# A change to a kernel

A Trainium2 kernel in Tile. Each change is traced through the code before it is run; then its result is given, and at the end why.

## The inputs

From the reference program:

~~~python
D_MODEL = 1024
BATCH = 1
SEQ = 256
DEPTH = 2
GRID_W = 64
CTX_LEN = 256
N_MIXERS = 2
HEAD_DIM = 64
N_HEADS = D_MODEL // HEAD_DIM
DECAY_LORA = 64
AAA_LORA = 64
GATE_LORA = 128
CONV_W = 3
N_EXPERTS = 16
N_GROUPS = 4
EXPERTS_PER_GROUP = N_EXPERTS // N_GROUPS
TOP_K = 2
EXPERT_DIM = 512
N_RWKV = (DEPTH + N_MIXERS - 1) // N_MIXERS
N_SCONV = DEPTH // N_MIXERS
RMS_EPS = 1e-6
GN_EPS = 64e-5
L2_EPS = 1e-12
kernel_name = 'hybrid_rwkv7_shortconv_grouped_moe_prefix_dit'
_drawn_inputs = setup_inputs
def setup_inputs(seed: int = 0) -> dict:
    key = jax.random.key(seed)
    ks = iter(jax.random.split(key, 48))
    def nrm(shape, scale):
        return scale * jax.random.normal(next(ks), shape, jnp.float32)
    def uni(shape, lo, hi):
        return jax.random.uniform(next(ks), shape, jnp.float32, lo, hi)
    d, na, nb = D_MODEL, N_RWKV, N_SCONV
    inv = d ** -0.5
    return {
        'x': nrm((BATCH, SEQ, d), 1.0),
        'c': nrm((BATCH, d), 1.0),
        'ctx': nrm((BATCH, CTX_LEN, d), 1.0),
        'c_ctx': nrm((d,), 1.0),
        'ada_w': nrm((DEPTH, d, 6 * d), 0.5 * inv),
        'ada_b': nrm((DEPTH, 6 * d), 0.01),
        'norm_g': 1.0 + nrm((DEPTH, 2, d), 0.02),
        'rw_mu': uni((na, 6, d), 0.0, 1.0),
        'rw_w_rkv': nrm((na, 3, d, d), inv),
        'rw_w0': uni((na, 2, d), -6.0, -1.0),
        'rw_w1': nrm((na, 2, d, DECAY_LORA), inv),
        'rw_w2': nrm((na, 2, DECAY_LORA, d), 0.1 * DECAY_LORA ** -0.5),
        'rw_a0': nrm((na, 2, d), 0.1),
        'rw_a1': nrm((na, 2, d, AAA_LORA), inv),
        'rw_a2': nrm((na, 2, AAA_LORA, d), 0.5 * AAA_LORA ** -0.5),
        'rw_g1': nrm((na, d, GATE_LORA), inv),
        'rw_g2': nrm((na, GATE_LORA, d), GATE_LORA ** -0.5),
        'rw_k_k': 0.85 + nrm((na, d), 0.05),
        'rw_k_a': 1.0 + nrm((na, d), 0.05),
        'rw_r_k': nrm((na, N_HEADS, HEAD_DIM), 0.1),
        'rw_gn_w': 1.0 + nrm((na, d), 0.02),
        'rw_gn_b': nrm((na, d), 0.01),
        'rw_w_o': nrm((na, d, d), inv),
        'sc_w_in': nrm((nb, d, 3 * d), inv),
        'sc_conv': nrm((nb, CONV_W, d), CONV_W ** -0.5),
        'sc_w_out': nrm((nb, d, d), inv),
        'router_w': nrm((d, N_EXPERTS), inv),
        'router_b': nrm((N_EXPERTS,), 0.01),
        'moe_w_gate': nrm((DEPTH, N_EXPERTS, d, EXPERT_DIM), inv),
        'moe_w_up': nrm((DEPTH, N_EXPERTS, d, EXPERT_DIM), inv),
        'moe_w_down': nrm((DEPTH, N_EXPERTS, EXPERT_DIM, d), EXPERT_DIM ** -0.5),
        'final_g': 1.0 + nrm((d,), 0.02),
    }
def setup_inputs(seed=0):
    import zlib
    import numpy as np
    out = dict(_drawn_inputs(seed))
    spreads = {}
    factors = {'rw_w1': 8.0,
     'rw_w2': 4.591,
     'rw_r_k': 3.033,
     'rw_gn_w': 11.347,
     'rw_gn_b': 40.907,
     'final_g': 23.84}
    for name, (base, spread) in spreads.items():
        noise = np.random.default_rng([zlib.crc32(name.encode()), seed]).standard_normal(out[name].shape)
        drawn = base * np.exp(spread * noise) if base else spread * noise
        out[name] = __import__('jax').numpy.asarray(drawn.astype(out[name].dtype))
    for name, factor in factors.items():
        out[name] = (out[name] * factor).astype(out[name].dtype)
    return out
~~~

## The kernel

This version passes the check below. Parts that the changes do not touch are left out, as marked.

~~~python
import itertools
from contextlib import ExitStack
import numpy as np
import concourse.bass as bass
import concourse.tile as tile
from concourse import mybir
F32 = mybir.dt.float32
F32R = mybir.dt.float32r
AF = mybir.ActivationFunctionType
ALU = mybir.AluOpType
AX = mybir.AxisListType
PSUM = bass.MemoryType.PSUM
DRAM = bass.MemoryType.DRAM
D = 1024
T = 256
TC = 256
TT = T + TC
P = 128
# ... lines 19 to 78 left out
_CN = [("ident", 128), ("i2", 64), ("maskb", 128), ("unit", 2), ("maskg", 256), ("maskh", 64),
# ... lines 80 to 86 left out
def _constants():
# ... lines 88 to 90 left out
    def put(name, a):
        a = np.broadcast_to(np.asarray(a, np.float32).reshape(a.shape[0], -1), (P, dict(_CN)[name]))
# ... lines 93 to 98 left out
    put("unit", np.stack([p % 32 < 16, p % 32 >= 16], 1))
# ... lines 100 to 107 left out
    put("iota", np.broadcast_to(p[None], (P, P)))
    put("gidx", np.broadcast_to(4.0 - np.tile(np.arange(4), 2)[None], (P, 8)))
    put("eidx", np.broadcast_to(16.0 - np.tile(np.arange(16), 2)[None], (P, 32)))
    return c
class Kern:
    def __init__(self, tc, nc, io):
        self.tc, self.nc, self.io = tc, nc, io
    def split(self, hi, lo, src):
        self.nc.scalar.copy(hi, src)
# ... lines 117 to 124 left out
    def k(self, name, a=0, b=None):
        w = dict(_CN)[name]
        t, o = (self.cst, 0) if CO[name] < NC1 else (self.cst2, NC1)
        return t[:, CO[name] - o + a:CO[name] - o + (w if b is None else b)]
# ... lines 129 to 134 left out
        ring = self.ring if self.nw % (nb + ne) < nb else self.extra
# ... lines 136 to 138 left out
    def extra_ring(self, es, n, name):
        self.extra = es.enter_context(self.tc.tile_pool(name=name, bufs=n))
# ... lines 141 to 144 left out
    def ada(self, l, cg, into=None, ps=None):
        nc = self.nc
        ws = [self.wpiece(self.io["ada"][l, cg][:, 2048 * hf:2048 * hf + 2048], into and into[hf]) for hf in range(2)]
# ... lines 148 to 158 left out
        nc.vector.tensor_add(self.mod[l][:, cg * 4:cg * 4 + 4, :], t[:, :, 0:2],
                             self.v("ada_b", l * 48 + cg * 4, 4).unsqueeze(2).broadcast_to([P, 4, 2]))
    def adas(self, n):
        for _ in range(n):
            if self.todo:
                for _ in self.ada(*self.todo.pop(0)):
                    pass
                yield
    def rms_spread(self, ps, nt, pool, psum):
# ... lines 168 to 172 left out
        for t in range(nt):
            nc.tensor.transpose(pb[:, t * P:t * P + P], rs[:, 2 * t:2 * t + 1].broadcast_to([P, P]), self.k("ident"))
# ... lines 175 to 181 left out
    def setup(self, es):
        tc, nc, io = self.tc, self.nc, self.io
        self.nw, self.nextra, self.nring = 0, 0, 2
        self.keep = es.enter_context(tc.tile_pool(name="keep", bufs=1))
        self.ring = es.enter_context(tc.tile_pool(name="ring", bufs=2))
        self.small = es.enter_context(tc.tile_pool(name="small", bufs=1))
# ... lines 188 to 201 left out
    def rwkv_proj(self, right):
        tc, nc, io = self.tc, self.nc, self.io
        xsr = right.enter_context(tc.tile_pool(name="p1xr", bufs=1, side="right"))
        wsp = right.enter_context(tc.tile_pool(name="p1ws", bufs=2, side="right"))
        vop = right.enter_context(tc.tile_pool(name="p1vo", bufs=2, side="right"))
        psr = right.enter_context(tc.tile_pool(name="p1pr", bufs=2, side="right", space=PSUM))
        with ExitStack() as es:
            big = es.enter_context(tc.tile_pool(name="p1big", bufs=1))
            xsl = es.enter_context(tc.tile_pool(name="p1xl", bufs=1))
            tmp = es.enter_context(tc.tile_pool(name="p1tmp", bufs=2))
            psl = es.enter_context(tc.tile_pool(name="p1ps", bufs=2, space=PSUM))
            self.extra_ring(es, 2, "p1ring")
            ps2 = es.enter_context(tc.tile_pool(name="p1n", bufs=2, space=PSUM))
# ... lines 215 to 224 left out
                h = wsp.tile([P, *n], F32R, tag="wh", name="wh")
# ... lines 226 to 249 left out
            raw.append(self.wpiece(io["rk"][1, 0][:, 2048:]))
# ... lines 251 to 272 left out
            def columns(half):
                c = slice(4 * half, 4 * half + 4)
                made = []
                for which, (a, b, h, k) in zip((1, 0), cols):
                    i = nc.vector.scalar_tensor_tensor(a[:, c], self.mod[0][:, 8 + 4 * half:12 + 4 * half, which], 1.0,
                                                   self.v("norm_g", 4 * half, 4), op0=ALU.add, op1=ALU.mult)
                    made.append(i)
# ... lines 280 to 296 left out
            def mixing_k(out, fb):
# ... lines 298 to 301 left out
                hi = nc.scalar.copy(out[0][:, fb], x1[:, fb])
                eng = nc.gpsimd if fb % 2 and fb > GP else nc.vector
                return hi, eng.tensor_sub(out[1][:, fb], x1[:, fb], out[0][:, fb].bitcast(F32))
            def behind(instructions):
                es = ExitStack()
                for i in instructions:
                    es.enter_context(tc.issue_after(i.ins))
                return es
            def mixing(which, n, out, where, start=None):
# ... lines 311 to 316 left out
                for fb in range(NB):
# ... lines 318 to 322 left out
                    nc.scalar.copy(out[0][:, fb], t)
# ... lines 324 to 327 left out
            def advance(n):
                for _ in range(n):
                    while todo and next(todo[0], 0) == 0:
                        todo.pop(0)
            def drain(gen):
                for _ in gen:
# ... lines 334 to 337 left out
            def defer(*gens):
# ... lines 339 to 341 left out
                for g in gens:
                    if next(g, 0) != 0:
                        pend.append(g)
# ... lines 345 to 347 left out
            def proj_fm(x, wi, n, done, steps, begun=()):
# ... lines 349 to 354 left out
                for i in range(0, len(begun), 2):
# ... lines 356 to 358 left out
                    ready.append(wsplit(self.wpiece(piece(i // 2 + 2))))
# ... lines 360 to 369 left out
            def k_done(fb, pt):
                kt = tmp.tile([P, TT], F32, tag="ko", name="ko", bufs=3)
                nc.scalar.copy(kt, pt)
# ... lines 373 to 385 left out
                nc.scalar.copy(rx, rn.unsqueeze(2).broadcast_to([P, 8, 64]))
# ... lines 387 to 394 left out
            def r_done(fb, pt):
                rt = tmp.tile([P, TT], F32, tag="ko", name="ro", bufs=3)[:, :T]
                nc.scalar.copy(rt, pt)
# ... lines 398 to 400 left out
            def prepare(which, n, where, start=None):
                mix[which] = []
                g = mixing(which, n, mix[which], where, start)
                todo.append(g)
                return g
            def lora(which, j, n, func, dst):
# ... lines 407 to 418 left out
                for d in range(2):
                    hi, lo = slice(64 * d, 64 * d + 64), slice(64 - 64 * d, 128 - 64 * d)
                    nc.scalar.copy(dst[d][hi], t[hi])
# ... lines 422 to 444 left out
                gate = [i for fb in range(4) for i in mixing_k(mix[1], fb)][-4:]
            if not GW:
                split = [wsplit(raw[0], 2)]
            if GN:
                with behind(i if CI < 2 else gate[:CN]):
                    for fb in range(4, NB):
                        neighbours(fb)
            gate = gate if CI == 2 else [i for fb in range(4) for i in mixing_k(mix[1], fb)][-4:]
            with behind(gate):
                begin(0)
                next(ada[1])
                split.append(wsplit(raw[1]))
                begin(1)
                next(ada[3])
                for fb in range(4, NB):
                    premix(fb)
                    if fb == FA:
                        next(ada[1], 0)
                next(ada[3], 0)
                columns(1)
            late = [i for fb in range(4, NB) for i in mixing_k(mix[1], fb)][-4:]
            gate = late if GA else gate
            g = prepare(3, TT, ("L1", "L0"), modulate)
            proj_fm(mix[1], 1, TT, k_done, 1, begun)
            drain(g)
            drain(self.adas(PH1[0]))
            g = prepare(0, T, ("R0",))
            advance(3)
            lora(3, 0, TT, AF.Tanh, self.tw)
            drain(g)
            drain(self.adas(PH1[1]))
            g = [prepare(5, T, ("R1",)), prepare(4, TT, ("L0", "L1"))]
            proj_fm(mix[0], 0, T, r_done, 2)
            drain(g[0])
            drain(self.adas(PH1[2]))
            lora(5, 2, T, AF.Sigmoid, self.sg)
            drain(g[1])
            drain(self.adas(PH1[3]))
            g = prepare(2, TT, ("R0", "R1"))
            advance(4)
            lora(4, 1, TT, AF.Copy, self.ta)
            drain(g)
            drain(self.adas(PH1[4]))
        def project_v():
            xh, xl = mix[2]
            for half in range(2):
                for q in range(2):
                    wh, wl = wsplit(self.wpiece(io["wv"][half][:, 2048 * q:2048 * q + 2048]), WV)
                    wh = wh.rearrange("p (k m) -> p k m", k=NB)
                    wl = wl.rearrange("p (k m) -> p k m", k=NB)
                    for tt in range(4):
                        pt = psr.tile([P, 512], F32, tag="proj", name="vps")[:, :256]
                        for kc in range(NB):
                            s = slice(tt * P, tt * P + P)
                            self.mm3(pt, (xh[:, kc, s], xl[:, kc, s]), (wh[:, kc], wl[:, kc]),
                                     kc == 0, kc == NB - 1)
                        vt = vop.tile([P, 256], F32, tag="vo", name="vo")
                        nc.vector.tensor_copy(vt, pt)
                        o = half * 512 + q * 256
                        nc.sync.dma_start(self.v_d[tt * P:tt * P + P, o:o + 256], vt)
                        yield
        return project_v()
    def rwkv_wkv(self, project_v, right, h, outer):
        tc, nc, io = self.tc, self.nc, self.io
        with ExitStack() as es:
            kw = dict(reuse_waits="tile")
            early = es.enter_context(ExitStack())
            two = early.enter_context(tc.tile_pool(name="p2two", bufs=2, **kw))
# ... lines 513 to 519 stand in the diff
                    (eng or nc.gpsimd).memset(t, fill)
                return t
            def sets(pool, n):
                return {k: [[static([P, 4, w], f"{k}{n}{d}{w}", None, pool) for w in (64, P)] for d in range(2)]
                        for k in (("rd", "gq", "hk") if n < 2 else ("rd", "hk"))}
            al_bd = static([P, NCH, P], "al_bd")
            be_bd = static([P, 4, P], "be_bd")
            ka_bd = static([P, 4, P], "ka_bd")
            b_bd = [static([P, NCH, P], f"b_bd{d}", eng=nc.vector) for d in range(2)]
            at_bd = [static([P, NCH, P], f"at_bd{d}", None) for d in range(2)]
            maps = [sets(st, 0)]
# ... lines 531 to 537 stand in the diff
            kah = st.tile([P, NB], F32, name="kah")
            kai = st.tile([P, NB], F32, name="kai")
            nc.vector.tensor_scalar_mul(kah, self.v("k_a", 0, 8), 0.5)
            nc.vector.tensor_scalar(kai, kah, -1.0, 1.0, op0=ALU.mult, op1=ALU.add)
            wah = st.tile([P, 32], F32, name="wah")
            nc.vector.tensor_scalar_mul(wah, self.v("w0", 0, 32), 0.5)
            def halves(fn):
                for h in range(2):
                    fn(h, slice(64 * h, 64 * h + 64))
            def c64(t):
                return t.rearrange("p (c t) -> p c t", t=64)
            def pcopy(out, in_):
                nc.gpsimd.tensor_scalar_mul(out, in_, 1.0)
            class Pair:
                pass
            def load(fb):
                q = Pair()
                q.fb = fb
                q.fs = fs = slice(fb * P, fb * P + P)
                q.kt = two.tile([P, TT], F32, tag="kt", name="kt", bufs=1)
                nc.sync.dma_start(q.kt, self.k_d[fb])
                q.kk = two.tile([P, TT], F32, tag="kkh", name="kkh", bufs=1)
                nc.sync.dma_start(q.kk, self.kk_d[fb])
                l2 = two.tile([P, 4 * P], F32, tag="l2", name="l2", bufs=1)
                nc.sync.dma_start(l2, io["lora2"][fb][:, :4 * P])
                q.l2 = [two.tile([P, 4 * P], F32R, tag=f"l2{i}", name=f"l2{i}", bufs=1) for i in range(2)]
                nc.scalar.copy(q.l2[0], l2)
                (nc.vector if fb in L2E else nc.gpsimd).tensor_sub(q.l2[1], l2, q.l2[0].bitcast(F32))
                q.rt = two.tile([P, T], F32, tag="rt", name="rt", bufs=1)
                nc.sync.dma_start(q.rt, self.r_d[fb])
                q.ea = [None] * 2
                q.yg = h[:, fb, :]
                q.b = [b_bd[2 * (fb % 2) + d] for d in range(2)]
                q.at = [at_bd[2 * (fb % 2) + d] for d in range(2)]
                q.rd, q.hk, q.gq = maps[fb % 3]["rd"], maps[fb % 3]["hk"], maps[fb % 2]["gq"]
                return q
            def load_late(q):
                fb, fs = q.fb, q.fs
                q.vt = two2.tile([P, 2, P], F32, tag="vt", name="vt", bufs=2)
                nc.sync.dma_start(q.vt, self.v_d[TC:TT, fs].rearrange("(a p) f -> p a f", p=P))
                q.g2 = two2.tile([P, P], F32, tag="g2", name="g2", bufs=2)
                nc.sync.dma_start(q.g2, io["lora2"][fb][:, 4 * P:])
                q.vbd = v_bd[fb % 2]
                halves(lambda h, hs: nc.sync.dma_start(
                    q.vbd[hs, :, hs], self.v_d[:, fb * P + 64 * h:fb * P + 64 * h + 64]
                    .rearrange("(c s) f -> s c f", s=64)))
            def first(q, d):
                fb, o = q.fb, -1 if d else 1
                wp = pp.tile([P, 512], F32, tag="ada", name="wp")
                for i in range(2):
                    nc.tensor.matmul(wp, q.l2[i][:, d * P:d * P + P], self.tw[d], start=i == 0, stop=i == 1)
                ap_ = pp.tile([P, 512], F32, tag="ada", name="ap_")
                for i in range(2):
                    nc.tensor.matmul(ap_, q.l2[i][:, (2 + d) * P:(3 + d) * P], self.ta[d], start=i == 0, stop=i == 1)
                ws = el.tile([P, TT], F32, tag="ws", name="ws")
                nc.scalar.activation(ws, wp, AF.Tanh, bias=wah[:, 8 * d + fb:8 * d + fb + 1], scale=0.5)
                at = el.tile([P, TT], F32, tag="at", name="at", bufs=2)
                nc.scalar.activation(at, ap_, AF.Tanh, bias=wah[:, 16 + 8 * d + fb:16 + 8 * d + fb + 1], scale=0.5)
                yield
                if O2:
                    nc.scalar.activation(ws, ws, AF.Identity, bias=self.k("one2", 0, 1))
                else:
                    nc.vector.tensor_scalar_add(ws, ws, 1.0)
                ls = c64(el.tile([P, TT], F32, tag="ls", name="ls", bufs=2))
                nc.vector.tensor_tensor_scan(out=ls.rearrange("p c t -> p (c t)")[:, ::o],
                                             data0=rst.rearrange("p c t -> p (c t)"), data1=ws[:, ::o],
                                             initial=0.0, op0=ALU.mult, op1=ALU.add)
# ... lines 605 to 613 left out
            def second(q, d):
# ... lines 615 to 621 left out
                if d == 0:
# ... lines 623 to 625 left out
                        q.kdsum = two2.tile([P, T], F32, tag="kdl", name="kdl", bufs=1)
                    q.apl = two.tile([P, 2, NCH, 64], F32, tag="apl", name="apl")
                    pcopy(q.kdsum, kd[:, TC:])
                else:
                    nc.gpsimd.tensor_add(q.kdsum, q.kdsum, kd[:, TC:])
                    nc.vector.scalar_tensor_tensor(q.kdsum, q.kdsum, self.v("r_k", fb), q.rt,
                                                   op0=ALU.mult, op1=ALU.mult)
                yield
                q.bk = bk = el.tile([P, 2 * TT], F32, tag="bk", name="bk").rearrange("p (c a t) -> p c a t", a=2, t=64)
                nc.vector.scalar_tensor_tensor(at, at, 1.0, q.kk, op0=ALU.add, op1=ALU.mult)
                nc.vector.scalar_tensor_tensor(bk[:, :, 0, ::o], c64(at), 0.5, ex, op0=ALU.mult, op1=ALU.mult)
                (nc.gpsimd if OK else nc.vector).tensor_mul(bk[:, :, 1, :], c64(kd), ex)
                halves(lambda h, hs: nc.scalar.copy(be_bd[hs, :, hs], bk[hs, 4:, 0, :]))
                halves(lambda h, hs: nc.scalar.copy(ka_bd[hs, :, hs], bk[hs, 4:, 1, :]))
                rdc, rdl = q.rd[d]
                i2b = self.k("i2").unsqueeze(1).broadcast_to([P, 4, 64])
                nc.gpsimd.tensor_mul(rdc, i2b, tot[:, 0:4].broadcast_to([P, 4, 64]))
                nc.gpsimd.tensor_mul(rdl[:, :, 0:64], i2b, tot[:, 4:8].broadcast_to([P, 4, 64]))
                (nc.gpsimd if OL else nc.vector).tensor_mul(rdl[:, :, 64:], c64(q.rt), incl[:, 4:8])
                yield
            def pre(q, d):
                bt = el.tile([P, 4, P], F32, tag="ws", name="bt")
                nc.gpsimd.tensor_mul(bt, q.bk[:, :4].rearrange("p c a t -> p c (a t)"),
                                     q.ea[d][4][:, 0:4].broadcast_to([P, 4, P]))
                mb = self.k("maskb", 64 * d, 64 * d + 64).unsqueeze(1).broadcast_to([P, 4, 64])
                for g in range(2):
                    w = 64 if g == 0 else P
                    cs = slice(4 * g, 4 * g + 4)
                    pab = pq_.tile([P, 4, P], F32, tag="q", name="pab")
                    for j in range(4):
                        nc.tensor.matmul(pab[:, j], al_bd[:, 4 * g + j],
                                         q.bk[:, 4 * g + j].rearrange("p a t -> p (a t)"), start=True, stop=True)
                    nc.scalar.copy(q.apl[:, d, cs, :], pab[:, :, 0:64])
                    if OB >> g & 1:
                        bt_ = el.tile([P, 4, 64], F32, tag="bm", name="bm")
                        nc.scalar.copy(bt_, pab[:, :, 64:])
                        halves(lambda h, hs: nc.gpsimd.tensor_mul(q.b[d][hs, cs, hs], bt_[hs], mb[hs]))
                    else:
                        halves(lambda h, hs: nc.vector.tensor_mul(q.b[d][hs, cs, hs], pab[hs, :, 64:], mb[hs]))
                    yield
                    pat = pq_.tile([P, 4, P], F32, tag="q", name="pat")
                    for j in range(4):
                        nc.tensor.transpose(pat[:, j], al_bd[:, 4 * g + j], self.k("ident"))
                    nc.scalar.copy(q.at[d][:, cs], pat)
                    yield
                    if g == 0:
                        pq = pq_.tile([P, 4, P], F32, tag="q", name="pq")
                        for j in range(4):
                            nc.tensor.transpose(pq[:, j], bt[:, j], self.k("ident"))
                        for i, dst in enumerate((q.gq[d][0], q.hk[d][0])):
                            halves(lambda h, hs: nc.scalar.copy(dst[hs], pq[64 * i:64 * i + 64, :, hs]))
                        yield
                        continue
                    for dst, stat, mk in ((q.gq[d][1], be_bd, "maskg"), (q.hk[d][1], ka_bd, "maskh")):
                        pq = pq_.tile([P, 4, P], F32, tag="q", name="pq")
                        for j in range(4):
                            nc.tensor.matmul(pq[:, j], stat[:, j], q.rd[d][1][:, j], start=True, stop=True)
                        if mk == "maskh":
                            nc.scalar.copy(dst[:, :, :64], pq[:, :, :64])
                            mq = self.k("maskh") if d else self.k("maskg", 64, P)
                            nc.vector.tensor_mul(dst[:, :, 64:], pq[:, :, 64:], mq.unsqueeze(1).broadcast_to([P, 4, 64]))
                        else:
                            mq = self.k("maskg", P * d, P * d + P)
                            nc.vector.tensor_mul(dst, pq, mq.unsqueeze(1).broadcast_to([P, 4, P]))
                        yield
            def inverse(q):
                for b in range(4):
# ... lines 693 to 702 stand in the diff
                for kk in range(31):
                    m, n = kk // 2 + 1, 31 - kk
                    u = el.tile([P, 144], F32, tag="lv", name="lv")
                    u = u[:, :m * n].rearrange("p (c i) -> p c i", i=n)
                    nc.vector.tensor_mul(u, a_l[:, kk:kk + 1, kk + 1:].broadcast_to([P, m, n]),
                                         t_l[:, 0:m, kk:kk + 1].broadcast_to([P, m, n]))
                    nc.vector.tensor_sub(t_l[:, 0:m, kk + 1:], t_l[:, 0:m, kk + 1:], u)
                    yield
                nc.vector.transpose(out=t_d.rearrange("p u j -> p j u"), in_=t_l)
                yield
            def solve(q, d):
                for b in range(4):
                    qs = slice(32 * b, 32 * b + 32)
                    nc.scalar.copy(d_bd[qs, :, qs].rearrange("p c (m a) -> p c m a", a=2),
                                   t_d.rearrange("p (a u) m -> p u m a", a=2)[qs, 8 * d:8 * d + 8])
                for h in range(2):
                    hs = slice(64 * h + 32, 64 * h + 64)
                    (nc.scalar.copy if OE else nc.vector.tensor_copy)(ao_bd[hs, :, 64 * h:64 * h + 32], q.apl[hs, d, :, 0:32])
                def product(g, stat, rhs, js=range(4), pq=None, stop=True):
                    w = 64 if g == 0 else P
                    new = pq is None
                    if new:
                        pq = pq_.tile([P, 4, P], F32, tag="q", name="pq")[:, :, :w]
                    for j in js:
                        nc.tensor.matmul(pq[:, j], stat[:, 4 * g + j], rhs[:, j], start=new and (stop or j == 0),
                                         stop=stop, skip_group_check=not stop or not new)
                    return pq
                y0, u, py = [None] * 2, [None] * 2, [None] * 2
                tk = el.tile([P, TT], F32, tag="kd", name="kd")
                tb = el.tile([P, 2 * TT], F32, tag="bk", name="bk")
                for g in range(2):
                    w = 64 if g == 0 else P
                    y0[g] = (tk, tb)[g][:, :4 * w].rearrange("p (j w) -> p j w", w=w)
                    py[g] = product(g, d_bd, q.gq[d][g], stop=not O6 >> g & 1)
                    nc.scalar.copy(y0[g], py[g])
                    yield
                for g in range(2):
                    w = 64 if g == 0 else P
                    u[g] = (tk, tb)[g][:, 4 * w:8 * w].rearrange("p (j w) -> p j w", w=w)
                    nc.scalar.activation(u[g], product(g, ao_bd, y0[g]), AF.Copy, scale=-1.0 if O6 >> g & 1 else 1.0)
                    yield
                for g in range(2):
                    if O6 >> g & 1:
                        nc.scalar.copy(y0[g], product(g, d_bd, u[g], pq=py[g]))
                    else:
                        nc.vector.tensor_sub(y0[g], y0[g], product(g, d_bd, u[g]))
                    yield
                for g in range(2):
                    j0, j1 = ((1 - d, 4 - d), (0, 4))[g]
                    nc.vector.tensor_sub(q.rd[d][g][:, j0:j1], q.rd[d][g][:, j0:j1],
                                         product(g, q.at[d], y0[g], range(j0, j1))[:, j0:j1])
                    yield
                    nc.vector.tensor_sub(q.hk[d][g], q.hk[d][g], product(g, q.b[d], y0[g]))
                    yield
            def chain(q):
                q.yt = yt = two2.tile([P, 2, P], F32, tag="yt", name="yt", bufs=1)
                po = [[None] * NCH for _ in range(2)]
                def where(i, d):
                    return i // 4, (3 - i % 4 if d else i % 4)
                def hpart(i, d):
                    g, j = where(i, d)
                    m = 64 if g == 0 else P
                    po[d][i] = pc.tile([P, 512], F32, tag="pc", name="po")[:m, :P]
                    nc.tensor.matmul(po[d][i], q.hk[d][g][:, j], q.vbd[:, 4 * g + j], start=True, stop=i == 0)
                for i in range(NCH):
                    for d in range(2):
                        g, j = where(i, d)
# ... lines 770 to 773 left out
                        if i < NCH - 1:
                            sn = s_bd[d][(i + 1) % 2]
                            nc.vector.tensor_copy(sn[0:64, 0:64], p[0:64, 0:64])
                            nc.scalar.copy(sn[64:, 64:], p[0:64, 64:])
                        if g == 1:
                            y = yt[64 * (j % 2):64 * (j % 2) + 64, j // 2, :]
                            if i < 6:
                                nc.scalar.copy(y, p[64:, :])
# ... lines 782 to 784 left out
            def finish(q):
# ... lines 786 to 794 left out
                nc.gpsimd.tensor_mul(bv, bv, bn.unsqueeze(2).broadcast_to([P, 4, 64]))
# ... lines 796 to 800 left out
                nc.vector.tensor_sub(y4, y4, mean.unsqueeze(2).broadcast_to([P, 4, 64]))
# ... lines 802 to 805 left out
                nc.vector.tensor_mul(y4, y4, mean.unsqueeze(2).broadcast_to([P, 4, 64]))
# ... lines 807 to 820 left out
                    yield from g
            def late(n, gen):
                for _ in range(n):
                    yield
                yield from gen
            def drive(*gw):
                gens = [[g, w, 0.0] for g, w in gw if g is not None]
                while gens:
                    x = min(gens, key=lambda x: x[2])
                    try:
                        next(x[0])
                        x[2] += 1.0 / x[1]
                    except StopIteration:
                        gens.remove(x)
            def urgent(gen, n):
                done = object()
                while True:
                    with tc.high_priority(n):
                        if next(gen, done) is done:
                            return
                    yield
            def both(q):
                yield from second(q, 0)
                yield from first(q, 1)
                yield from pre(q, 0)
                yield from second(q, 1)
                yield from pre(q, 1)
            cur = load(0)
            drive((project_v, 16), (adas(PV), PV), (seq(first(cur, 0), both(cur), inverse(cur)), 57))
            right.close()
            two2 = es.enter_context(tc.tile_pool(name="p2two2", bufs=2, side="right", **kw))
            st3 = es.enter_context(tc.tile_pool(name="p2st3", bufs=1, side="right", **kw))
            solving = es.enter_context(ExitStack())
            st2 = solving.enter_context(tc.tile_pool(name="p2st2", bufs=1, side="right", **kw))
            pc = es.enter_context(tc.tile_pool(name="p2pc", bufs=2, space=PSUM, **kw))
            b_bd += [static([P, NCH, P], f"b_bd{2 + d}", 0.0, st2) for d in range(2)]
            at_bd += [static([P, NCH, P], f"at_bd{2 + d}", None, st2) for d in range(2)]
            maps += [sets(st3, 1), sets(st2, 2)]
            nxt = load(1)
            d_bd = static([P, NCH, P], "d_bd", 0.0, st2, nc.vector)
            ao_bd = static([P, NCH, P], "ao_bd", 0.0, st2, nc.vector)
            if not VB:
                v_bd = [static([P, NCH, P], f"v_bd{i}", 0.0, st3) for i in range(2)]
                s_bd = [[static([P, P], f"s_bd{d}{i}", 0.0, st3) for i in range(2)] for d in range(2)]
            if not VB:
                load_late(cur)
            for i, _ in enumerate(seq(first(nxt, 0), both(nxt))):
                if VB and i == VB:
                    v_bd = [static([P, NCH, P], f"v_bd{i}", 0.0, st3) for i in range(2)]
                    s_bd = [[static([P, P], f"s_bd{d}{i}", 0.0, st3) for i in range(2)] for d in range(2)]
                    load_late(cur)
            prev = None
            for fb in range(NB):
                inv = inverse(nxt) if nxt else iter(())
                half = itertools.islice(inv, SPLIT)
                nn = load(fb + 2) if fb + 2 < NB else None
                drive((seq(solve(cur, 0), solve(cur, 1)), 20), (half, SPLIT),
                      (finish(prev) if prev else None, 3), (adas(ADA1[fb]), ADA1[fb]),
                      (late(LATE if fb else LATE0, first(nn, 0)) if nn else None, (LATE if fb else LATE0) + 2))
                if nxt:
                    load_late(nxt)
                    drive((chain(cur), 16), (inv, 33 - SPLIT), (both(nn) if nn else None, 22),
                          (adas(ADA2[fb]), ADA2[fb]))
                prev, cur, nxt = cur, nxt, nn
            early.close()
            solving.close()
            self.open_post(outer)
            ro = Routing(self, 0, h, pc, "pc")
            ro.begin()
            yh, yl = [t.rearrange("p t f -> p (t f)").rearrange("p (f t) -> p f t", t=T) for t in ro.h2t]
            acc = [pq_.tile([P, 2, T], F32, tag="q", name="oacc") for _ in range(4)]
            prev.yg = ro.pool.tile([P, T], F32, name="yg7", bufs=1)
            def project(kc, src):
                self.split(yh[:, kc], yl[:, kc], src)
                if kc == NB - 2:
                    nc.sync.dma_start(h, io["x"].rearrange("p (f t) -> p f t", f=NB)[:, :, TC:])
                wh, wl = self.wnext(NB)
                for fo in range(NB):
                    pt = acc[fo // 2][:, fo % 2]
                    for i, (w, y) in enumerate(((wh, yh), (wh, yl), (wl, yh))):
                        nc.tensor.matmul(pt, w[:, fo], y[:, kc], start=kc + fo % 2 + i == 0,
                                         stop=kc == NB - 1 and i == 2, skip_group_check=True)
                    yield
            drive((urgent(seq(chain(prev), finish(prev)), 200), 19),
                  (seq(*[project(kc, h[:, kc]) for kc in range(NB - 1)]), 7 * NB),
                  (adas(ADA2[NB - 1]), ADA2[NB - 1]))
            assert not self.todo
            for fo, _ in enumerate(project(NB - 1, prev.yg)):
                self.residual(0, 2, fo, h, acc[fo // 2][:, fo % 2])
                ro.block(fo - 1)
            self.ahead(4)
            ro.block(NB - 1)
        return ro
    def sources(self):
        io = self.io
        def pieces(*tiles):
            for src in tiles:
                for q in range(src.shape[-1] // 2048):
                    yield src[:, 2048 * q:2048 * q + 2048]
        def experts(l):
            for e in range(E + 1):
                if e < E:
                    yield from pieces(io["wg"][l, e], io["wu"][l, e])
                if e:
                    yield from pieces(io["wd"][l, e - 1])
        yield from pieces(*[io["wo"][i] for i in range(NB // 2)])
        yield from experts(0)
        for i in (2, 3, 4, 5, 0, 1):
            yield from pieces(io["sc_in"][i])
        yield from pieces(io["sc_out"][0], io["sc_out"][1])
        yield from experts(1)
    def ahead(self, n):
        while len(self.ready) < n:
            if not self.loaded:
                src = next(self.src, None)
                if src is None:
                    return
                t = self.wpiece(src)
                self.loaded += [t[:, :1024], t[:, 1024:]]
            w = self.loaded.pop(0)
            h = self.ws.tile([P, 1024], F32R, tag="wh", name="wh")
            l = self.ws.tile([P, 1024], F32R, tag="wl", name="wl")
            self.nc.scalar.copy(h, w)
            self.nsplit += 1
            eng = self.nc.gpsimd if self.nsplit % self.pool_share == 0 else self.nc.vector
            eng.tensor_sub(l, w, h.bitcast(F32))
            self.ready.append((h, l))
    def wnext(self, k):
        self.ahead(1)
        w = self.ready.pop(0)
        self.ahead(AHEAD)
        return [x.rearrange("p (k n) -> p k n", k=k) for x in w]
    def fill(self, *groups):
        pt = self.ps.tile([P, 512], F32, tag="m", name="fillps")
        self.open = []
        for i, g in enumerate(groups):
            a = self.ada(*g, ps=pt[:, P * i:P * i + P])
            next(a)
            next(a)
            self.open.append(a)
    def filled(self):
        for a in self.open:
            next(a, None)
        self.open = []
    def dense(self, act, n, done, first=1, before=None):
        fo = 0
        while fo < NB:
            ws = [self.wnext(NB) for _ in range(1 if fo else first)]
            pts = [self.ps.tile([P, 512], F32, tag="m", name="dps")[:, :n] for _ in ws]
# ... lines 970 to 980 left out
    def square(self, pool, h, fb, acc, dve=True):
        sq = acc[:, fb] if fb < 2 else pool.tile([P, T], F32, tag="sq", name="sq", bufs=4)
        self.nc.scalar.activation(sq, h[:, fb], AF.Square)
        if 1 < fb < NB - 1:
            eng = self.nc.vector if dve and fb % 2 == 0 else self.nc.gpsimd
            eng.tensor_add(acc[:, fb % 2], acc[:, fb % 2], sq)
        return sq
    def inv_rms(self, pool, acc, last, touch=None):
        nc = self.nc
        pr = self.ps.tile([P, 512], F32, tag="m", name="rmsps")
        for t in range(2):
            for i, sq in enumerate((acc[:, 1], acc[:, 0], last)):
# ... lines 993 to 1004 left out
    def touch(self, func, after, scale=1.0):
        self.nc.scalar.activation(self.small.tile([P, 1], F32, tag="touch", name="touch"), after[:, 0:1], func,
                                  scale=scale)
    def spread(self, pool, rs):
        pb = self.ps.tile([P, 512], F32, tag="m", name="rmspb")[:, :T]
        for t in range(2):
            self.nc.tensor.transpose(pb[:, t * P:t * P + P], rs[:, 2 * t:2 * t + 1].broadcast_to([P, P]),
# ... lines 1012 to 1015 left out
        self.nc.scalar.copy(sb, pb)
        return sb
    def open_post(self, es):
        tc, nc, io = self.tc, self.nc, self.io
        post = es.enter_context(tc.tile_pool(name="post", bufs=1))
        self.extra_ring(es, NRING, "moring")
        self.ws = es.enter_context(tc.tile_pool(name="ws", bufs=WSB))
# ... lines 1023 to 1028 left out
    def run(self, stop=None):
        tc, nc, io = self.tc, self.nc, self.io
        with ExitStack() as es:
            self.setup(es)
            dr = es.enter_context(tc.tile_pool(name="dr", bufs=1, space=DRAM))
# ... lines 1034 to 1038 left out
            with ExitStack() as e2:
                mid = e2.enter_context(tc.tile_pool(name="mid", bufs=1, side="right"))
                self.tw, self.ta = [[mid.tile([P, TT], F32R, name=f"{n}{d}") for d in range(2)] for n in ("tw", "ta")]
                self.sg = mid.tile([P, T], F32, name="sg")
                self.ps_ada = e2.enter_context(tc.tile_pool(name="psada", bufs=2, space=PSUM))
                right = e2.enter_context(ExitStack())
# ... lines 1045 to 1049 left out
            self.ps = es.enter_context(tc.tile_pool(name="ps", bufs=2, space=PSUM))
            self.moe(0, h, ro, lambda step: self.conv(h, step))
            self.moe(1, h, self.ro, lambda step: self.final(h, step))
    def final(self, h, step):
        tc, nc = self.tc, self.nc
        with self.tc.tile_pool(name="fin", bufs=2) as pool:
            hn = pool.tile([P, NB, T], F32, name="hn", bufs=1)
            acc = pool.tile([P, 4, T], F32, name="acc2", bufs=1)
            pr = self.ps.tile([P, 512], F32, tag="m", name="rmsps")
            for fb in range(NB):
# ... lines 1060 to 1063 left out
                sq = pool.tile([P, T], F32, tag="sq", name="sq", bufs=4) if b else acc[:, a]
                nc.scalar.activation(sq, h[:, fb], AF.Square)
                if b:
                    add = (nc.vector if a == 3 else nc.gpsimd).tensor_add(acc[:, a], acc[:, a], sq)
                    if a == 2:
                        added = add
                    for t in range(2):
                        nc.tensor.matmul(pr[:, 2 * t:2 * t + 2], acc[:, a, t * P:t * P + P], self.k("one2"),
# ... lines 1072 to 1081 left out
            for i in range(4):
                f = slice(2 * i, 2 * i + 2)
                nc.vector.tensor_mul(hn[:, f], h[:, f], pb.unsqueeze(1).broadcast_to([P, 2, T]))
                (nc.sync, nc.scalar)[i % 2].dma_start(out[:, f], hn[:, f])
    def conv(self, h, step):
        tc, nc, io = self.tc, self.nc, self.io
        n = T + 2
        with ExitStack() as es:
            narrow, self.ps = self.ps, Turns(self.ps, es.enter_context(tc.tile_pool(name="cvps", bufs=2, space=PSUM)))
            self.fill(*FILL[1])
            self.ro = ro = Routing(self, 1, h, self.ps, "m")
            pool = es.enter_context(tc.tile_pool(name="cv", bufs=2))
            one = es.enter_context(tc.tile_pool(name="cv1", bufs=1))
# ... lines 1095 to 1098 left out
            acc = one.tile([P, 2, T], F32, name="acc1")
            a, b = self.mod_cols(1, 0, 2, 0, "l1")
            bb = b.unsqueeze(2).broadcast_to([P, NB, 2])
# ... lines 1102 to 1112 left out
            for fb in range(NB):
                last = self.square(pool, h, fb, acc, SQ & 1)
# ... lines 1115 to 1117 left out
            def norm():
                pb.append(self.spread(pool, self.inv_rms(pool, acc, last)))
# ... lines 1120 to 1157 left out
    def first_max(self, pool, oh, val, n, idx, tag):
# ... lines 1159 to 1163 left out
        nc.vector.tensor_tensor(out=o3, in0=v3, in1=m.unsqueeze(2).broadcast_to([P, 2, n]), op=ALU.is_equal)
        nc.vector.tensor_mul(oh, oh, idx)
        nc.vector.tensor_reduce(m, o3, axis=AX.X, op=ALU.max)
        nc.vector.tensor_tensor(out=o3, in0=idx.rearrange("p (t n) -> p t n", n=n),
                                in1=m.unsqueeze(2).broadcast_to([P, 2, n]), op=ALU.is_equal)
    def route_groups(self, ro, pool):
# ... lines 1170 to 1181 left out
        nc.vector.tensor_add(sel.rearrange("p (t e) -> p t e", t=2), s3,
                             self.v("rb", 0, 16).unsqueeze(1).broadcast_to([P, 2, 16]))
# ... lines 1184 to 1200 left out
    def route_experts(self, pool, s, sel, gh):
# ... lines 1202 to 1208 left out
        nc.vector.tensor_mul(m4, sel.rearrange("p (g e) -> p g e", e=4), gh.unsqueeze(2).broadcast_to([P, 8, 4]))
        nc.vector.tensor_add(m4, m4, low.unsqueeze(2).broadcast_to([P, 8, 4]))
# ... lines 1211 to 1221 left out
        nc.vector.tensor_mul(c3, c3, den.unsqueeze(2).broadcast_to([P, 2, 16]))
# ... lines 1223 to 1233 left out
    def moe(self, l, h, ro, then):
        tc, nc, io = self.tc, self.nc, self.io
        with ExitStack() as outer:
            psa = outer.enter_context(tc.tile_pool(name="mopa", bufs=1, space=PSUM))
            es = outer.enter_context(ExitStack())
            one, h2t = ro.one, ro.h2t
            es.push(ro.outer)
            psy = es.enter_context(tc.tile_pool(name="mopy", bufs=2, space=PSUM))
# ... lines 1242 to 1248 left out
            pool = es.enter_context(tc.tile_pool(name="mo", bufs=2))
            acc = [t[:, f] for t in [psa.tile([P, NB // 2, T], F32, name=f"acc{i}") for i in range(2)]
# ... lines 1251 to 1262 left out
            def gates(g, i, grp, tag=""):
# ... lines 1264 to 1270 left out
                nc.scalar.copy(st, pt[:, :T])
# ... lines 1272 to 1274 left out
            def scatter(yh, yl, st, first, last, blocks=range(NB)):
# ... lines 1276 to 1278 left out
                for fb, i in order:
                    nc.tensor.matmul(acc[fb], (yh, yl)[i][:, fb * P:fb * P + P], st,
                                     start=first and fb % 2 + i == 0, stop=last and i == 1, skip_group_check=True)
            def gather(g0, both=False):
# ... lines 1283 to 1308 left out
                gx.append((g, xe))
# ... lines 1310 to 1345 left out
            for _ in gather(0, True):
# ... lines 1347 to 1351 left out
            def rest():
                with tc.If(over > P):
                    for grp in range(4):
# ... lines 1355 to 1367 left out
                        for j in range(4):
                            e = 4 * grp + j
                            outs = []
                            for name in ("wg", "wu"):
# ... lines 1372 to 1376 left out
                                outs.append(pt)
# ... lines 1378 to 1384 left out
                            for hf in range(2):
# ... lines 1386 to 1391 left out
                                nc.scalar.copy(yo, pt)
                                for f in range(4):
                                    nc.tensor.matmul(acc[hf * 4 + f], yo[:, f * P:f * P + P], st.bitcast(F32),
                                                     start=False, stop=True, skip_group_check=True)
            out = mid = more = None
            for e in range(E + 1):
# ... lines 1398 to 1421 left out
                if mid is not None:
                    if e % 4 == 1:
                        y = [psy.tile([P, 512], F32, tag="y", name="y") for _ in range(2)]
# ... lines 1425 to 1430 left out
            then(lambda fb: self.residual(l, 5, fb, h, acc[fb]))
class Turns:
    def __init__(self, *pools):
        self.pools, self.n = pools, 0
    def tile(self, *a, **kw):
        self.n += 1
        return self.pools[self.n % 2].tile(*a, **kw)
class Routing:
    def __init__(self, kern, l, h, ps, tag):
        self.kern, self.l, self.h, self.ps, self.tag = kern, l, h, ps, tag
        nc = kern.nc
        self.outer, self.es = ExitStack(), ExitStack()
        self.one = self.outer.enter_context(kern.tc.tile_pool(name=f"mo1{l}", bufs=1))
        self.h2t = [self.one.tile([P, 2, D], F32R, name=f"h2t{i}") for i in range(2)]
        pool = self.pool = self.es.enter_context(kern.tc.tile_pool(name=f"ro{l}", bufs=2))
# ... lines 1446 to 1450 left out
        self.acc = pool.tile([P, 2, T], F32, name="acc3", bufs=1)
    def begin(self):
        nc, kern, rwb = self.kern.nc, self.kern, self.rwb
        self.a, self.b = kern.mod_cols(self.l, 24, 2 * self.l + 1, 0, f"m{self.l}")
        if IDD:
            (nc.scalar, nc.gpsimd, nc.sync)[IDD - 1].dma_start(
                self.idrw[:, :, :P], kern.io["cst"][:, CO["ident"]:CO["ident"] + P].unsqueeze(1).broadcast_to([P, NB, P]))
        else:
            nc.gpsimd.tensor_scalar_mul(self.idrw[:, :, :P], kern.k("ident").unsqueeze(1).broadcast_to([P, NB, P]), 1.0)
        nc.vector.tensor_mul(self.idrw[:, :, P:], kern.rw, self.a.unsqueeze(2).broadcast_to([P, NB, E]))
        nc.vector.tensor_mul(rwb, kern.rw, self.b.unsqueeze(2).broadcast_to([P, NB, E]))
# ... lines 1462 to 1464 left out
    def tile(self, name):
        return self.ps.tile([P, 512], F32, tag=self.tag, name=name)
    def block(self, fb):
# ... lines 1468 to 1473 left out
        self.last = kern.square(self.pool, self.h, fb, self.acc)
# ... lines 1475 to 1478 left out
        nc.scalar.copy(self.ht[:, :, fb], pt[:, :, :P])
    def norm(self, pool):
        self.rs = self.kern.inv_rms(pool, self.acc, self.last, AF.Sigmoid)
# ... lines 1482 to 1496 left out
def host_inputs(inp):
# ... lines 1498 to 1512 left out
    vec = np.concatenate([z.reshape(-1, P).T for z in cols]
                         + [np.broadcast_to(f["router_b"][None], (P, E))], 1)
# ... lines 1515 to 1556 left out
~~~

## The check

Each version is built for the chip and then run in the instruction-level simulator with its race detector on. The run must end, and the outputs must be finite and agree with the reference within bounds. A version can fail by a data race, a semaphore race, a deadlock, NaN or inf, wrong values, a read of memory that it has not written, or a refusal by the build. The simulator fills memory that was never written with NaN and refuses most reads of bytes that still belong to an earlier tile. Tile gives a tile its slot at its first write; tiles of one tag take their slots in the order in which the code first writes them, while other ready work may be reordered; a deadlock over slots is found when the kernel is built. The race detector takes semaphore waits and drains, with what follows from them, as order. Queue order serves between TensorE's matmuls and transposes, except in the row-tile case below; on another engine it does not order a compute instruction's write after an earlier compute instruction's read, whatever the distance. It also counts as data races, when nothing orders them, two engines on one PSUM bank and 32-partition quadrant, reads included; two matmuls from different row tiles of one tiling mode into one bank and quadrant; and two Pool instructions in which different Q7 cores both read or both write the same 16 partitions, the cores being counted from each operand's start partition. A wait on an engine's compute instruction covers its earlier compute instructions. Most reads of SBUF or PSUM bytes last written under another tensor's name are refused, padding included.

## Change 1, to the kernel above

~~~diff
--- before.py
+++ after.py
@@ -513,7 +513,8 @@
             el = early.enter_context(tc.tile_pool(name="p2el", bufs=1, **kw))
             st = early.enter_context(tc.tile_pool(name="p2st", bufs=1, **kw))
             pp = self.ps_ada
-            pq_ = es.enter_context(tc.tile_pool(name="p2pq", bufs=4, space=PSUM, **kw))
+            pq_ = es.enter_context(tc.tile_pool(name="p2pq", bufs=3, space=PSUM, **kw))
+            pst = es.enter_context(tc.tile_pool(name="p2pt", bufs=1, space=PSUM, **kw))
             def static(shape, name, fill=0.0, pool=None, eng=None):
                 t = (pool or st).tile(shape, F32, name=name)
                 if fill is not None:
@@ -531,7 +532,11 @@
             peb = [static([P, NCH, 65], f"peb{d}", 1.0) for d in range(2)]
             a_d = static([P, 16, 32], "a_d", None)
             a_l = static([P, 32, 32], "a_l", None)
-            t_l = static([P, 16, 32], "t_l", None)
+            t_l = static([P, 16, 32], "t_l", None, pst)
+            t_0 = static([P, 16, 32], "t_0")
+            for a in range(2):
+                nc.gpsimd.tensor_scalar_mul(t_0.rearrange("p m r -> p (m r)")[:, a:a + 511:34],
+                                            self.k("unit", a, a + 1).broadcast_to([P, 16]), 1.0)
             t_d = static([P, 32, 16], "t_d", None)
             rst = static([P, NCH, 64], "rst", 1.0)
             nc.gpsimd.memset(rst[:, :, 0:1], 0.0)
@@ -693,10 +698,7 @@
                     qs = slice(32 * b, 32 * b + 32)
                     cs = slice(32 * (b % 2), 32 * (b % 2) + 32)
                     nc.scalar.copy(a_d[qs], q.apl.rearrange("p d c t -> p (d c) t")[qs, :, cs])
-                nc.gpsimd.memset(t_l, 0.0)
-                for a in range(2):
-                    pcopy(t_l.rearrange("p m r -> p (m r)")[:, a:a + 511:34],
-                          self.k("unit", a, a + 1).broadcast_to([P, 16]))
+                nc.scalar.copy(t_l, t_0)
                 nc.vector.transpose(out=a_l.rearrange("p j (a u) -> p j a u", a=2),
                                     in_=a_d.rearrange("p u j -> p j u").unsqueeze(2).broadcast_to([P, 32, 2, 16]))
                 yield
~~~

### Trace

1. The diff, hunk by hunk.
- Hunk 1: PSUM pool `p2pq` (tag "q") goes from 4 bufs to 3; a new PSUM pool `p2pt` (`pst`, bufs=1) is entered on `es`.
- Hunk 2: `t_l` [128,16,32] fp32 moves from SBUF pool `st` to PSUM pool `pst`; a new SBUF tile `t_0` in `st` is zeroed and given the unit pattern once, on GpSimd.
- Hunk 3: in `inverse`, the GpSimd memset and two `pcopy` writes of `t_l` are replaced by `nc.scalar.copy(t_l, t_0)`.

2. PSUM space. `t_l` is 16×32×4 = 2048 bytes per partition, exactly one bank. A "q" tile [P,4,P] fp32 is 4×128×4 = 2048 bytes, one bank; `oacc` [P,2,T] is 2×256×4 = 2048 bytes, one bank. Before: `p2pq` 4 + `psada` 2 + 2 (`p1pr`, then `p2pc` after `right.close()`) = 8 banks. After: 3 + 1 + 2 + 2 = 8 banks. The Trainium skill, "PSUM — Partial Sum Buffer", gives 8 banks of 2 KiB per partition, so the total fits as before.

3. Does any GpSimd instruction now touch PSUM? `static([P, 16, 32], "t_l", None, pst)` passes `fill=None`, so `if fill is not None:` skips the memset. The three GpSimd writes of `t_l` in `inverse` are removed by hunk 3. The new GpSimd instructions address `t_0` and the constants, both in SBUF. The printed users of `t_l` are one ScalarE copy and VectorE instructions only.

4. Contents of `t_0`. `static([P, 16, 32], "t_0")` takes `fill=0.0` and memsets all 512 columns. For a=0 the slice `0:511:34` gives 0, 34, …, 510, 16 elements; for a=1 the slice `1:512:34` gives 1, 35, …, 511, 16 elements. Both match `broadcast_to([P, 16])` and the removed `pcopy` lines, since `pcopy` is `tensor_scalar_mul(out, in_, 1.0)`. All three instructions cover partitions 0 to 127 from partition 0, so each Q7 core writes its own 16 partitions. Every byte is written under the name `t_0` before `nc.scalar.copy(t_l, t_0)`. No later line writes `t_0`, so each of the 8 `inverse` calls starts from the same image. SBUF use is unchanged: 2048 bytes leave `st` and 2048 enter.

5. Operand legality in `inverse`.
- `nc.scalar.copy(t_l, t_0)`: an fp32 ScalarE write to PSUM, a 4-byte dtype, covering the whole tile.
- `nc.vector.tensor_mul(u, a_l[...], t_l[:, 0:m, kk:kk + 1]...)`: one SBUF input, one PSUM input.
- `nc.vector.tensor_sub(t_l[...], t_l[...], u)`: one PSUM input, `u` in SBUF, fp32 output to PSUM. The same skill page allows VectorE at most one tensor input from PSUM, and both instructions keep to that.
- Trips: kk=0 gives m=1, n=31, 31 elements; kk=15 gives m=8, n=16, 128; kk=16 gives m=9, n=15, 135; kk=30 gives m=16, n=1, 16. All fit `u` of 144 and rows 0:16 of `t_l`.
- `nc.vector.transpose(out=t_d..., in_=t_l)` now reads PSUM. The Trainium skill, "VectorE: DVE Perf Modes", lists SBUF as the destination of this transpose, and `t_d` is still in SBUF. Whether a PSUM source is accepted is not settled by the printed lines; this stays an open risk of a build refusal.

6. Order on the `t_l` bank. The ScalarE copy of call n+1 overwrites what the VectorE transpose of call n reads. Both name the same tile, so Tile draws the write-after-read wait across engines, and the read-after-write wait from the copy to the first `tensor_mul`. The tile fills its bank alone, so no other tile's user shares that bank. The removed GpSimd block carried only its own waits on `t_l`, which the copy now carries.

7. Are three "q" slots enough in `pre` and `solve`? In `pre`, `pab`, `pat` and `pq` are each written and read before the next `yield`. In `solve`, with both `O6` bits set, `py[0]` and `py[1]` stay live until `product(g, d_bd, u[g], pq=py[g])`. Between them `product(g, ao_bd, y0[g])` takes a third slot and frees it after the ScalarE activation, which depends on `ao_bd` and `y0[g]`. That is 2 held + 1 transient = 3. The value of `O6` is left out; the worst case fits. `both(nn)` runs in a different `drive` from `solve`, so its tiles do not fall between these in code order.

8. Are three slots enough for `acc`? The line is unchanged: `acc = [pq_.tile([P, 2, T], F32, tag="q", name="oacc") for _ in range(4)]`. Four tiles share tag "q", which now has 3 slots. `project(kc, src)` writes `pt = acc[fo // 2][:, fo % 2]` for fo in 0..7; `v("k_a", 0, 8)` and D/P = 8 give NB = 8.
- kc=0, fo=0,1: `acc[0]` first written, slot 1 of 3.
- kc=0, fo=2,3: `acc[1]`, slot 2.
- kc=0, fo=4,5: `acc[2]`, slot 3.
- kc=0, fo=6: `acc[3]` needs a slot, and none is free.

9. When is a slot released? `acc[0]` accumulates through kc=7 (`stop=kc == NB - 1 and i == 2`) and its last reader is `self.residual(0, 2, fo, h, acc[fo // 2][:, fo % 2])` for fo=1 in the final loop. Could ready work be reordered so that `acc[0]` runs all eight kc trips first, is read, and hands its slot to `acc[3]`? That needs the weights of kc=0..7 for `acc[0]` while the kc=0 weights remain held for `acc[3]`.

10. The weights. `wh, wl = self.wnext(NB)` returns one pair per kc, allocated by `self.ws.tile([P, 1024], F32R, tag="wh", name="wh")` and tag "wl" from a pool with `bufs=WSB`. `w[:, fo]` for fo=6,7 is read only by the `acc[3]` matmuls, so each pair kc=0..7 stays live until `acc[3]` has its slot. With WSB slots, pair number WSB cannot be written until pair 0 is released. The cycle is: `acc[3]` waits for the release of `acc[0]`, `acc[1]` or `acc[2]`; each of those waits for its kc=7 matmuls; those wait for weight pair 7; pair 7 waits for a "wh" slot held by pair 0; pair 0 waits for the `acc[3]` matmuls. It closes for any WSB below 8. The value of WSB is left out. A pair costs 2×4096 = 8 KiB per partition, so 8 pairs would be 64 KiB, beside the `moring` ring, `h2t` (16 KiB) and `h`; the `ahead`/`wnext` streaming of a few pairs points to a smaller ring.

11. Weighing. Space, GpSimd legality, the contents of `t_0` and the order on `t_l` close in steps 2 to 6, and `solve` fits three slots. Four `oacc` tiles in three slots, tied through the weight ring, form a cycle on every schedule when WSB is below 8, and a slot deadlock is found at build. The PSUM source of the VectorE transpose is only a possible refusal, and ranks below it. The forecast is a deadlock at the first write of `acc[3]`.

Verdict before the run: it deadlocks (chance of passing: 6 in 100).

### Result

The version deadlocked.

~~~text
DeadlockException: Deadlock detected!
Tile oacc_6809 (needed by I-6901, InstMatmult from kernel.py::903) is waiting for a slot of tag 'q' of pool 'p2pq' (bufs=3); all of that tag's slots are held by oacc_6806, oacc_6807, oacc_6808.
Tile wh_6956 (needed by I-6958, InstTensorCopy from kernel.py::945) is waiting for a slot of tag 'wh' (without tag= or offset=, a tile's tag is its name) of pool 'ws' (bufs=4); all of that tag's slots are held by wh_6820, wh_6824, wh_6830, wh_6909.
Tile w_7556 (needed by I-7557, InstDMACopy from kernel.py::137) is waiting for a slot of tag 'w' (without tag= or offset=, a tile's tag is its name) of pool 'moring' (bufs=6); all of that tag's slots are held by w_6954, w_7044, w_7139, w_7325, w_7359, w_7361.
Tile w_7636 (needed by I-7637, InstDMACopy from kernel.py::137) is waiting for a slot of tag 'w' (without tag= or offset=, a tile's tag is its name) of pool 'ring' (bufs=2); all of that tag's slots are held by w_7276, w_7323.
If the tiles on a line above must be live at the same time, raise bufs= for their tag or give some of them another tag.
  line 1554, in kernel: with tile.TileContext(nc) as tc:
~~~

## Trying a fix

Steps 8 to 10 name this fault: `oacc_6809` waits for a `p2pq` slot (bufs=3), and `wh_6956` for one of `ws` (bufs=4). A repair owes the fourth accumulator a bank; all eight are reserved, but `t_l`'s is idle after the last `inverse`, so it can serve.

~~~diff
--- before.py
+++ after.py
@@ -891,5 +891,6 @@
             ro.begin()
             yh, yl = [t.rearrange("p t f -> p (t f)").rearrange("p (f t) -> p f t", t=T) for t in ro.h2t]
-            acc = [pq_.tile([P, 2, T], F32, tag="q", name="oacc") for _ in range(4)]
+            acc = [pq_.tile([P, 2, T], F32, tag="q", name="oacc") for _ in range(3)]
+            acc.append(pst.tile([P, 2, T], F32, tag="t_l", name="oacc"))
             prev.yg = ro.pool.tile([P, T], F32, name="yg7", bufs=1)
             def project(kc, src):
~~~

Three accumulators fill `p2pq`, and the fourth takes the `t_l` slot of 2048 bytes after the last transpose, so weight pair 0 can be released. PSUM stays at 8 banks, and the first matmul with `start` clears the reused bank's bits. What remains is a left-out user of tag "q" in `finish`, which four held slots would already have blocked, and a VectorE transpose that reads PSUM, now reached by the run. Passing is likely. Chance of passing: 82 in 100.

The patched version passed the check.

The run confirms that three "q" slots and the `t_l` bank hold the four accumulators, and that the check accepts the VectorE transpose out of PSUM; the patched version was not run on a chip. The patch cures the fault for the check and keeps every line of the change. Its price is that the fourth accumulator's first write waits for the last use of `t_l`. That `finish` takes no "q" tile was inferred around left-out lines.

## Why change 1 failed

Tiles that must be live at once need as many slots in their tag; the message states this rule. In the passing kernel `bufs=4` gave the four `oacc` tiles one slot each, so no accumulator had to wait for another's `self.residual(...)`, and weight pairs could be released as the contraction went on. The change lowered the count and left the `range(4)` line as it was.

On a chip. The build stops while the instructions are being ordered, so no program exists and nothing reaches a chip.

The trace in hindsight. The forecast was right. Steps 8 to 10 decided it, and they hold. Step 10 rested on the left-out WSB and guessed it below 8; the message gives `bufs=4`. Step 7 took the worst case of the left-out `O6`; the patched version keeps `bufs=3` and gets through `solve`. Step 5's doubt about `nc.vector.transpose(..., in_=t_l)` from PSUM is settled for build and simulator only: the patched version keeps that line and passes, but it was not run on a chip.

To carry over. When a change lowers `bufs` of a pool, find every allocation of that tag, including lines far from the diff, and count the tiles live at once; accumulators that span a whole contraction loop each hold a slot until their last reader.
